# A change to a kernel

A Trainium2 kernel in Tile. Each change is traced through the code before it is run; then its result is given, and at the end why.

## The inputs

From the reference program:

~~~python
D_MODEL = 2048
BATCH = 1
SEQ = 256
DEPTH = 1
DEC_BATCH = 8
DEC_SEQ = 8
PAST_LEN = 256
PAGE_SIZE = 128
N_MEM = 256
FOX_HEADS = 8
FOX_HEAD_DIM = 128
FOX_WIDTH = FOX_HEADS * FOX_HEAD_DIM
Q_BLOCK = 128
SSD_HEADS = 16
SSD_HEAD_DIM = 64
SSD_WIDTH = SSD_HEADS * SSD_HEAD_DIM
SSD_GROUPS = 2
SSD_HEADS_PER_GROUP = SSD_HEADS // SSD_GROUPS
SSD_STATE = 128
SSD_CHUNK = 128
CONV_WIDTH = 4
CONV_DIM = SSD_WIDTH + 2 * SSD_GROUPS * SSD_STATE
MIX_WIDTH = FOX_WIDTH + SSD_WIDTH
XATTN_HEADS = 4
XATTN_HEAD_DIM = 128
XATTN_WIDTH = XATTN_HEADS * XATTN_HEAD_DIM
D_FF = 5632
FFN_RESIDUAL = 0.5
EPS = 1e-6
IN_SPLITS = (FOX_WIDTH, 2 * FOX_WIDTH, 3 * FOX_WIDTH, 3 * FOX_WIDTH + FOX_HEADS,
             3 * FOX_WIDTH + FOX_HEADS + SSD_WIDTH,
             3 * FOX_WIDTH + FOX_HEADS + SSD_WIDTH + CONV_DIM)
IN_PROJ_WIDTH = IN_SPLITS[-1] + SSD_HEADS
kernel_name = "fox_ssd_parallel_heads_macaron_decode_step"
~~~

The reference program's inputs, by name, type and shape:

~~~text
x_prompt: float32 [1, 256, 2048]
x_sample: float32 [8, 8, 2048]
cache_fox_k: float32 [1, 20, 128, 8, 128]
cache_fox_v: float32 [1, 20, 128, 8, 128]
cache_fox_logf: float32 [1, 20, 128, 8]
cache_mem_k: float32 [1, 8, 256, 4, 128]
cache_mem_v: float32 [1, 8, 256, 4, 128]
state_ssm: float32 [1, 8, 16, 64, 128]
state_conv: float32 [1, 8, 3, 1536]
page_table: int32 [8, 2]
mem_prompt: float32 [1, 256, 2048]
ffn1_norm: float32 [1, 2048]
ffn1_w_gate: float32 [1, 2048, 5632]
ffn1_w_up: float32 [1, 2048, 5632]
ffn1_w_down: float32 [1, 5632, 2048]
mix_norm: float32 [1, 2048]
w_in: float32 [1, 2048, 5656]
fox_b_f: float32 [1, 8]
fox_q_norm: float32 [1, 128]
fox_k_norm: float32 [1, 128]
conv_w: float32 [1, 4, 1536]
conv_b: float32 [1, 1536]
ssd_dt_bias: float32 [1, 16]
ssd_A_log: float32 [1, 16]
ssd_D: float32 [1, 16]
ssd_out_norm: float32 [1, 1024]
w_out: float32 [1, 2048, 2048]
xattn_norm: float32 [1, 2048]
mem_norm: float32 [1, 2048]
xattn_w_q: float32 [1, 2048, 512]
xattn_w_kv: float32 [1, 2048, 1024]
xattn_q_norm: float32 [1, 128]
xattn_k_norm: float32 [1, 128]
xattn_w_o: float32 [1, 512, 2048]
ffn2_norm: float32 [1, 2048]
ffn2_w_gate: float32 [1, 2048, 5632]
ffn2_w_up: float32 [1, 2048, 5632]
ffn2_w_down: float32 [1, 5632, 2048]
~~~

## The kernel

This version passes the check below. Parts that the changes do not touch are left out, as marked.

~~~python
from contextlib import ExitStack
import numpy as np
import concourse.bass as bass
from concourse import mybir
F32 = mybir.dt.float32
F32R = mybir.dt.float32r
I32 = mybir.dt.int32
AF = mybir.ActivationFunctionType
ALU = mybir.AluOpType
AX = mybir.AxisListType
PSUM = bass.MemoryType.PSUM
P = 128
D = 2048
KD = D // P
TP = 256
TS = 64
T = TP + TS
DFF = 5632
NF = DFF // P
FC = 4
NCH = NF // FC
H = 8
B = 8
XH = 4
NH = 16
NMEM = 256
EPS = 1e-6
NEG = -1e30
SCALE = 128.0 ** -0.5
V_G1, V_GM, V_GX, V_GE, V_G2 = 0, 16, 32, 48, 64
V_FQ, V_FK, V_XQ, V_XK = 80, 81, 82, 83
V_CW, V_CB, V_D, V_GO = 84, 132, 144, 152
V_BIAS, V_AL = 160, 161
NV = 162
# ... lines 35 to 38 left out
def constants():
# ... lines 40 to 76 left out
    c1[:, C_BM:C_BM + 8] = np.where(np.arange(8)[None, :] == (i % 64 // 8)[:, None], 1.0, 0.0)
    return c0, c1, c2
class Layer:
    def __init__(self, ctx, tc, I, O):
        self.tc, self.nc, self.I, self.O = tc, tc.nc, I, O
        self.ctx = ctx
        self.slot, self.due, self.queue, self.at, self.regs = 0, {}, [], 0, {}
    def pool(self, name, bufs=1, side=None):
        return self.tc.tile_pool(name=name, bufs=bufs, side=side, reuse_waits="tile")
    def step(self, g):
        w = next(g, 0)
        if w:
            self.due.setdefault(self.slot + w, []).append(g)
    def spawn(self, g, after=1):
        self.due.setdefault(self.slot + after, []).append(g)
    def tick(self):
        self.slot += 1
        for g in self.due.pop(self.slot, []):
            self.step(g)
        if self.queue and self.slot >= self.at:
            gap, g = self.queue.pop(0)
            self.at = self.slot + gap
            self.step(g)
    def drain(self):
        while self.due or self.queue:
            self.tick()
    def unit(self, dram):
        nc, g = self.nc, self.g
        w = g.tile([P, 1024], F32, tag="wr", name="wr", bufs=WR_BUFS)
        nc.sync.dma_start(out=w, in_=dram)
        h = g.tile([P, 1024], F32R, tag="wh", name="wh", bufs=WH_BUFS)
        nc.scalar.copy(out=h, in_=w)
        l = g.tile([P, 1024], F32R, tag="wl", name="wl", bufs=WH_BUFS)
        nc.vector.tensor_tensor(out=l, in0=w, in1=h.bitcast(F32), op=ALU.subtract)
        return h, l
    def mm3(self, out, wh, wl, xh, xl, first, last):
        mm = self.nc.tensor.matmul
        mm(out=out, lhsT=wh, rhs=xh, start=first, stop=False)
        mm(out=out, lhsT=wh, rhs=xl, start=False, stop=False)
        mm(out=out, lhsT=wl, rhs=xh, start=False, stop=last)
    def dense(self, units, xh, xl, ks, n=T):
        ps = self.ps.tile([P, 512], F32, tag="mm", name="mm", bufs=2)
        if not isinstance(xh, list):
            xh, xl = [xh[:, k, :] for k in ks], [xl[:, k, :] for k in ks]
        i = 0
        for dram in units:
            h, l = self.unit(dram)
            for u in range(8):
                k = ks[i]
                self.mm3(ps[:, :n], h[:, u * P:(u + 1) * P], l[:, u * P:(u + 1) * P], xh[k], xl[k],
                         i == 0, i == len(ks) - 1)
                i += 1
            self.tick()
        return ps
    def small(self, cols=512, name="sm"):
        return self.ps.tile([P, cols], F32, tag="sm", name=name, bufs=4)
    def long(self, name):
        return self.ps.tile([P, 512], F32, tag="acc", name=name, bufs=2)
    def split(self, h, l, x, gain=None):
        nc = self.nc
        if gain is None:
            nc.scalar.copy(out=h, in_=x)
            nc.vector.tensor_tensor(out=l, in0=x, in1=h.bitcast(F32), op=ALU.subtract)
        else:
            nc.scalar.activation(out=h, in_=x, func=AF.Identity, scale=gain)
            nc.vector.scalar_tensor_tensor(out=l, in0=x, scalar=gain, in1=h.bitcast(F32), op0=ALU.mult,
                                           op1=ALU.subtract)
    def square_into(self, acc, x, first, n=T):
        nc = self.nc
        if first:
            nc.scalar.activation(out=acc, in_=x, func=AF.Square)
        else:
            s = self.g.tile([P, T], F32, tag="sq", name="sq", bufs=2)
            nc.scalar.activation(out=s[:, :n], in_=x, func=AF.Square)
            nc.gpsimd.tensor_tensor(out=acc, in0=acc, in1=s[:, :n], op=ALU.add)
    def rstd(self, acc, count, tag="r", n=T, pool=None):
        r = (pool or self.g).tile([P, T], F32, tag=tag, name=tag, bufs=1)
        self.spawn(self.rstd_steps(r, acc, count, n))
        return r
    def rstd_steps(self, r, acc, count, n):
        nc = self.nc
        ps = self.small(name="ssq")
        nc.tensor.matmul(out=ps[:, :n], lhsT=self.ones, rhs=acc, start=True, stop=True)
        nc.scalar.activation(out=r[:, :n], in_=ps[:, :n], func=AF.Sqrt, bias=self.eps, scale=1.0 / count)
        nc.vector.reciprocal(out=r[:, :n], in_=r[:, :n])
        yield 0
    def new_x(self, pool=None):
        g = self.g
        self.xh = (pool or g).tile([P, KD, T], F32R, tag="xa", name="xh")
        self.xl = g.tile([P, KD, T], F32R, tag="xb", name="xl")
        self.acc = g.tile([P, T], F32, tag="acc", name="acc", bufs=2)
    def feed(self, m, x, gain):
        self.split(self.xh[:, m, :], self.xl[:, m, :], x, self.vec[:, gain + m:gain + m + 1])
        self.square_into(self.acc, x, m == 0)
    def ffn(self, x, wgu, wd, finish):
        nc = self.nc
        r = self.rstd(self.acc, D)
        xh, xl = self.xh, self.xl
        with self.pool("ffn", 2) as fp:
            def down(c, hh, hl):
                for mp in range(8):
                    h, l = self.unit(wd[c, mp])
                    for m2 in range(2):
                        m = 2 * mp + m2
                        ps = self.small()
                        for k in range(FC):
                            o = (m2 * FC + k) * P
                            self.mm3(ps[:, :T], h[:, o:o + P], l[:, o:o + P], hh[:, k, :], hl[:, k, :], k == 0,
                                     k == FC - 1)
                        nc.vector.scalar_tensor_tensor(out=x[:, m, :], in0=ps[:, :T], scalar=0.5, in1=x[:, m, :],
                                                       op0=ALU.mult, op1=ALU.add)
                        if c == NCH - 1:
                            finish(m)
            prev = None
            for c in range(NCH):
                hh = fp.tile([P, FC, T], F32R, tag="hh", name="hh")
                hl = fp.tile([P, FC, T], F32R, tag="hl", name="hl")
                for j in range(FC):
                    m = c * FC + j
                    pg = self.dense([wgu[0][m, 0], wgu[0][m, 1]], xh, xl, range(KD))
                    a = fp.tile([P, T], F32, tag="a", name="a")
                    nc.vector.tensor_tensor(out=a, in0=pg[:, :T], in1=r, op=ALU.mult)
                    nc.scalar.activation(out=a, in_=a, func=AF.Silu)
                    pu = self.dense([wgu[1][m, 0], wgu[1][m, 1]], xh, xl, range(KD))
                    u = fp.tile([P, T], F32, tag="u", name="u")
                    nc.vector.tensor_tensor(out=u, in0=pu[:, :T], in1=r, op=ALU.mult)
                    nc.vector.tensor_tensor(out=u, in0=u, in1=a, op=ALU.mult)
                    self.split(hh[:, j, :], hl[:, j, :], u)
                if prev is not None:
                    down(*prev)
                prev = (c, hh, hl)
            down(*prev)
    def gates_in(self, ps, r):
        u = self.h.tile([P, T], F32, tag="v", name="u", bufs=2)[:48]
        self.nc.vector.tensor_tensor(out=u, in0=ps[:48, :T], in1=r[:48], op=ALU.mult)
        return u
    def gates(self, u):
        nc, m = self.nc, self.h
        vec, sgn = self.vec, self.sgn
        R = 48
        tb = m.tile([P, 2], F32, tag="tb", name="tb")
        nc.vector.tensor_tensor(out=tb[:R, 0:1], in0=vec[:R, V_BIAS:V_BIAS + 1], in1=sgn[:R], op=ALU.mult)
        nc.scalar.activation(out=tb[32:48, 1:2], in_=vec[32:48, V_AL:V_AL + 1], func=AF.Exp)
        nc.vector.tensor_scalar(out=u, in0=u, scalar1=sgn[:R], scalar2=tb[:R, 0:1], op0=ALU.mult, op1=ALU.add)
        e = m.tile([P, T], F32, tag="qk", name="e", bufs=4)[:R]
        nc.vector.scalar_tensor_tensor(out=e, in0=u, scalar=-1.0, in1=u, op0=ALU.mult, op1=ALU.max)
        nc.scalar.activation(out=e, in_=e, func=AF.Exp, scale=-1.0)
        yield 2
        s = m.tile([P, T], F32, tag="qk", name="s", bufs=4)[:R]
# ... lines 226 to 229 left out
        s2 = m.tile([P, T], F32, tag="qk", name="s2", bufs=4)[:R]
# ... lines 231 to 243 left out
        lg = self.h.tile([P, T], F32, tag="qk", name="lg", bufs=4)
        nc.gpsimd.memset(lg[0:R], 0.0)
        nc.vector.tensor_scalar(out=lg[0:8], in0=u[0:8], scalar1=-1.0, scalar2=None, op0=ALU.mult)
        nc.sync.dma_start(out=self.O["logf"], in_=lg[0:8])
        for b in range(B):
            nc.sync.dma_start(out=self.lfp[8 * b:8 * b + 8, 256:264], in_=lg[0:8, TP + 8 * b:TP + 8 * b + 8])
        nc.vector.tensor_scalar(out=lg[32:48], in0=u[32:48], scalar1=tb[32:48, 1:2], scalar2=-1.0, op0=ALU.mult,
                                op1=ALU.mult)
        c2 = self.h.tile([P, T], F32, tag="v", name="c2", bufs=2)
# ... lines 253 to 259 left out
        for c in range(2):
            o = c * P
            nc.scalar.activation(out=st[96:112, o:o + P], in_=st[32:48, o:o + P], func=AF.Exp, scale=-1.0,
                                 bias=st[32:48, o + P - 1:o + P])
        av = st[32:48, TP:T].rearrange("p (b t) -> p b t", t=8)
        d = m.tile([P, B, 8], F32, tag="dts", name="dts")
        nc.vector.tensor_tensor(out=d[32:48], in0=av[:, :, 7:8].to_broadcast([16, B, 8]), in1=av, op=ALU.subtract)
        nc.scalar.activation(out=st[96:112, TP:T], in_=d[32:48].rearrange("p b t -> p (b t)"), func=AF.Exp)
        el = m.tile([P, 9], F32, tag="el", name="el")
        nc.scalar.activation(out=el[32:48, 0:1], in_=st[32:48, 255:256], func=AF.Exp)
        nc.scalar.activation(out=el[32:48, 1:9], in_=av[:, :, 7], func=AF.Exp)
        cd = m.tile([P, 9, 16], F32, tag="cdr", name="cdr")
        nc.vector.tensor_tensor(out=cd[32:48], in0=self.ident[32:48, 32:48].unsqueeze(1).to_broadcast([16, 9, 16]),
# ... lines 273 to 276 left out
        for k in range(3):
            n = P if k < 2 else TS
            nc.tensor.transpose(pt[:n, k * 112:(k + 1) * 112], st[0:112, k * P:k * P + n], self.ident[0:112, 0:112])
        nc.vector.tensor_copy(out=nt[:, 0:2, :], in_=pt[:, 0:224].rearrange("p (k c) -> p k c", k=2))
# ... lines 281 to 283 left out
        nc.vector.tensor_scalar(out=na[0:TS, 2, :], in0=nt[0:TS, 2, 32:48], scalar1=-1.0, scalar2=None, op0=ALU.mult)
        nc.scalar.activation(out=self.es[0:TS], in_=nt[0:TS, 2, 32:48], func=AF.Exp)
        pc = self.small(name="pcd")
        nc.tensor.matmul(out=pc[:, 0:144], lhsT=self.ones[32:48, :], rhs=cd[32:48].rearrange("p b h -> p (b h)"),
# ... lines 288 to 297 left out
        t = m.tile([P, 4, 8], F32, tag="ctt", name="ctt")
# ... lines 299 to 301 left out
    def conv(self, j, ps, r):
        nc, s, vec = self.nc, self.s, self.vec
        raw = s.tile([P, 347], F32, tag="raw", name="raw", bufs=2)
        pr = raw[:, 0:259]
        sm = raw[:, 259:347].rearrange("p (b t) -> p b t", t=11)
        nc.gpsimd.memset(raw[:, 0:3], 0.0)
        nc.gpsimd.tensor_copy(out=sm[:, :, 0:3], in_=self.spx[:, j, :, :])
        nc.vector.tensor_tensor(out=pr[:, 3:259], in0=ps[:, 0:TP], in1=r[:, 0:TP], op=ALU.mult)
        nc.vector.tensor_tensor(out=sm[:, :, 3:11], in0=ps[:, TP:T].rearrange("p (b t) -> p b t", t=8),
                                in1=r[:, TP:T].rearrange("p (b t) -> p b t", t=8), op=ALU.mult)
        nc.gpsimd.tensor_copy(out=self.cvo[:, j, 0, :], in_=pr[:, 256:259])
        nc.gpsimd.tensor_copy(out=self.cvo[:, j, 1:9, :], in_=sm[:, :, 8:11])
        a = s.tile([P, T], F32, tag="cva", name="cva", bufs=2)
        ap, as_ = a[:, 0:TP], a[:, TP:T].rearrange("p (b t) -> p b t", t=8)
        w = [vec[:, V_CW + 4 * j + i:V_CW + 4 * j + i + 1] for i in range(4)]
        cb = vec[:, V_CB + j:V_CB + j + 1]
        nc.vector.tensor_scalar(out=ap, in0=pr[:, 0:256], scalar1=w[0], scalar2=cb, op0=ALU.mult, op1=ALU.add)
        nc.vector.tensor_scalar(out=as_, in0=sm[:, :, 0:8], scalar1=w[0], scalar2=cb, op0=ALU.mult, op1=ALU.add)
        for i in range(1, 4):
            nc.vector.scalar_tensor_tensor(out=ap, in0=pr[:, i:i + 256], scalar=w[i], in1=ap, op0=ALU.mult,
                                           op1=ALU.add)
            nc.vector.scalar_tensor_tensor(out=as_, in0=sm[:, :, i:i + 8], scalar=w[i], in1=as_, op0=ALU.mult,
                                           op1=ALU.add)
        dst = self.xs[:, j, :] if j < 8 else self.bc[:, j - 8, :]
        nc.scalar.activation(out=dst, in_=a, func=AF.Silu)
    def blocks(self):
        return ((0, P), (P, P), (TP, TS))
    def bc_prep(self):
        nc, s = self.nc, self.s
        self.bn = s.tile([P, 2, 256], F32, tag="bn", name="bn")
        self.bs = s.tile([P, 256], F32, tag="bs", name="bs")
        for k, (o, n) in enumerate(self.blocks()):
            pt = self.small(name="ptb")
            for gr in range(2):
                nc.tensor.transpose(pt[:n, gr * P:(gr + 1) * P], self.bc[:, gr, o:o + n], self.ident)
            if k < 2:
                nc.scalar.copy(out=self.bn[:, k, :], in_=pt[:, 0:256])
            else:
                nc.scalar.copy(out=self.bs[0:TS], in_=pt[0:TS, 0:256])
                nc.scalar.copy(out=self.bs[TS:P], in_=pt[0:TS, 0:256])
        self.cb = s.tile([P, 2, T], F32, tag="cb", name="cb")
        self.cm, self.yo = [], []
        for gr in range(2):
            cm = s.tile([P, B, TS], F32, tag="cm", name="cm", bufs=2)
            nc.gpsimd.memset(cm, 0.0)
            self.cm.append(cm)
            dg = cm.rearrange("p b t -> p (b t)")
            dst = bass.AP(dg.tensor, dg.offset, [list(dg.ap[0]), [TS + 8, B], [1, 8]])
            nc.gpsimd.tensor_copy(out=dst, in_=self.bc[:, 2 + gr, TP:T].rearrange("p (b t) -> p b t", t=8))
        yield 1
        for gr in range(2):
# ... lines 353 to 358 left out
    def group(self, gr):
        nc, s = self.nc, self.s
        self.xdt = xdt = s.tile([P, 3, 512], F32, tag="xdt", name="xdt")
        for k, (o, n) in enumerate(self.blocks()):
            pt = self.small(name="ptx")
            for j in range(4):
# ... lines 365 to 370 left out
        for k, n in ((2, TS), (0, P), (1, P)):
            t = s.tile([P, 512], F32, tag="xde", name="xde", bufs=2)
            xe.append(t)
            nc.gpsimd.tensor_tensor(
                out=t[:n].rearrange("p (h q) -> p h q", q=64),
                in0=xdt[:n, k, :].rearrange("p (h q) -> p h q", q=64),
                in1=self.nt[:n, k, 96 + 8 * gr:104 + 8 * gr].unsqueeze(2).to_broadcast([n, 8, 64]), op=ALU.mult)
            if k == 2:
                self.xx = xx = s.tile([P, 512], F32R, tag="xx", name="xx")
                nc.scalar.copy(out=xx[0:TS], in_=t[0:TS])
                nc.vector.tensor_tensor(out=xx[TS:P], in0=t[0:TS], in1=xx[0:TS].bitcast(F32), op=ALU.subtract)
        yield 2
        sl = slice(gr * 512, (gr + 1) * 512)
        self.hs = hs = s.tile([P, 512], F32, tag="hs", name="hs")
        ps = self.small(name="pst")
        nc.tensor.matmul(out=ps, lhsT=self.bn[:, 0, gr * P:(gr + 1) * P], rhs=xe[1], start=True, stop=True)
        nc.scalar.copy(out=hs, in_=ps)
        h1 = s.tile([P, 512], F32, tag="xde", name="h1", bufs=2)
        nc.gpsimd.tensor_tensor(out=h1.rearrange("p (h q) -> p h q", q=64), in0=hs.rearrange("p (h q) -> p h q", q=64),
                                in1=self.cd[:, 0, 8 * gr:8 * gr + 8].unsqueeze(2).to_broadcast([P, 8, 64]),
                                op=ALU.mult)
        yield 1
        ps = self.small(name="pst")
        nc.tensor.matmul(out=ps, lhsT=self.bn[:, 1, gr * P:(gr + 1) * P], rhs=xe[2], start=True, stop=True)
        nc.vector.tensor_tensor(out=h1, in0=h1, in1=ps, op=ALU.add)
        nc.sync.dma_start(out=self.O["p_ssm"][:, sl], in_=h1)
    def sample_read(self, gr, b):
        nc, s = self.nc, self.s
        stt = s.tile([P, 512], F32, tag="ss", name="ss", bufs=5)
        nc.sync.dma_start(out=stt, in_=self.I["sst"][b, gr])
        yield 2
        if b == 0:
            self.pyo = self.long("pyo")
        nc.tensor.matmul(out=self.pyo[:TS], lhsT=self.cm[gr][:, b, :], rhs=stt, start=b == 0, stop=b == B - 1)
        gs = slice(gr * P, (gr + 1) * P)
        mask = self.c1[:, C_BM + b:C_BM + b + 1]
        bh = s.tile([P, P], F32R, tag="bh", name="bh", bufs=2)
        bl = s.tile([P, P], F32R, tag="bl", name="bl", bufs=2)
# ... lines 409 to 411 left out
        sv = stt.rearrange("p (h q) -> p h q", q=64)
        nc.gpsimd.tensor_tensor(
            out=sv, in0=sv, in1=self.cd[:, 1 + b, 8 * gr:8 * gr + 8].unsqueeze(2).to_broadcast([P, 8, 64]),
            op=ALU.mult)
        yield 1
        ps = self.small(name="pss")
# ... lines 418 to 421 left out
        if b == B - 1:
            yo = s.tile([P, 512], F32, tag="cm", name="yo", bufs=2)
# ... lines 424 to 428 left out
    def ssd_heads(self, j):
        nc, s = self.nc, self.s
        gr = j // 4
        e = s.tile([P, P], F32, tag="ebc", name="ebc", bufs=2)
        ws = []
        for hh in range(2):
# ... lines 435 to 438 left out
            w = s.tile([P, T], F32, tag="w", name="w", bufs=4)
# ... lines 440 to 455 left out
        py = self.small(name="py")
# ... lines 457 to 468 left out
    def gate(self, j, ps, r, between=None):
        nc = self.nc
        z = self.f.tile([P, T], F32, tag="z", name="z", bufs=2)
        nc.vector.tensor_tensor(out=z, in0=ps[:, :T], in1=r, op=ALU.mult)
        if between:
            between()
        nc.scalar.activation(out=z, in_=z, func=AF.Silu)
        y = self.xs[:, j, :]
        nc.vector.tensor_tensor(out=y, in0=y, in1=z, op=ALU.mult)
    def head_norms(self, vs, gains, outs, n=T):
        nc = self.nc
        pss = self.small(name="pss4")
        for i, v in enumerate(vs):
            s = self.g.tile([P, T], F32, tag="sq", name="sq", bufs=2)
# ... lines 483 to 486 left out
        rr = self.g.tile([P, T], F32, tag="sq", name="rr", bufs=2)
# ... lines 488 to 497 left out
    def softmax_rows(self, pool, x, n, tag):
        nc = self.nc
        mx = pool.tile([P, 4], F32, tag=tag + "mx", name=tag + "mx", bufs=2)
        for i, (src, dst) in enumerate(x):
            nc.vector.tensor_reduce(out=mx[:, i:i + 1], in_=src, axis=AX.X, op=ALU.max, negate=True)
        for i, (src, dst) in enumerate(x):
            nc.scalar.activation(out=dst, in_=src, func=AF.Exp, bias=mx[:, i:i + 1], accum_out=mx[:, 2 + i:3 + i])
        nc.vector.reciprocal(out=mx[:, 2:2 + len(x)], in_=mx[:, 2:2 + len(x)])
        for i, (src, dst) in enumerate(x):
            nc.vector.tensor_scalar(out=dst, in0=dst, scalar1=mx[:, 2 + i:3 + i], scalar2=None, op0=ALU.mult)
    def fox_heads(self, hs, qk, vv):
        gk = self.vec[:, V_FK:V_FK + 1]
        yield from self.head_norms(qk, (self.gq, gk, self.gq, gk), qk)
        yield 1
        for n, h in enumerate(hs):
            self.spawn(self.fox_prompt(h, qk[2 * n], qk[2 * n + 1], vv[n]), 1 + 2 * n)
    def fox_prompt(self, h, q, k, v):
# ... lines 515 to 521 left out
        vn = m.tile([P, TP], F32, tag="vn", name="vn", bufs=2)
# ... lines 523 to 530 left out
        l = m.tile([P, 384], F32, tag="l", name="l", bufs=2)
# ... lines 532 to 541 left out
        p = m.tile([P, 384], F32, tag="pt", name="pt", bufs=1)
# ... lines 543 to 548 left out
    def fox_past(self):
        nc, m = self.nc, self.m
        ix = m.tile([P, 2], I32, tag="ix", name="ix")
        pt = self.I["pt"]
        nc.gpsimd.dma_start(out=ix[0:64], in_=bass.AP(pt.tensor, pt.offset, [[2, 8], [0, 8], [1, 2]]))
        fx = m.tile([P, 2], F32, tag="fx", name="fx")
# ... lines 555 to 557 left out
        for j in range(2):
            iu = m.tile([P, 1], mybir.dt.uint32, tag="iu%d" % j, name="iu")
# ... lines 560 to 562 left out
    def page(self, b, j):
        if (b, j) not in self.regs:
            self.regs[b, j] = self.nc.sync.value_load(self.pgs[0:1, 2 * b + j:2 * b + j + 1], min_val=0,
                                                      max_val=self.npool - 1)
        return self.regs[b, j]
    def fox_unit(self, u):
# ... lines 569 to 573 left out
        def load_k(i):
            t = f.tile([P, 4, 264], F32, tag="kt", name="kt", bufs=4)
            for j in range(2):
                nc.sync.dma_start(
                    out=t[:, :, j * P:(j + 1) * P],
                    in_=self.I["ck"][bass.ds(self.page(b0 + i, j), 1), :, hf * 512:(hf + 1) * 512].rearrange(
                        "o d (h s) -> d (o h) s", h=4))
            o = 8 * (b0 + i)
            nc.gpsimd.tensor_copy(out=t[:, :, 256:264], in_=self.ks[:, hs, o:o + 8])
            kt.append(t)
        def load_v(i):
            t = f.tile([P, 2, 512], F32, tag="vt", name="vt", bufs=4)
            for j in range(2):
                nc.sync.dma_start(out=t[:, j, :], in_=self.I["cv"][bass.ds(self.page(b0 + i, j), 1), hf].rearrange(
                    "o s c -> s (o c)"))
            vp.append(t)
# ... lines 590 to 611 left out
        l = f.tile([P, 264], F32, tag="ls", name="ls", bufs=1)
# ... lines 613 to 615 left out
        pe = f.tile([P, 8, 8], F32, tag="pe", name="pe", bufs=1)
# ... lines 617 to 643 left out
        os_ = f.tile([P, P], F32, tag="os", name="os", bufs=1)
# ... lines 645 to 652 left out
    def mixer(self, x1):
        nc, I, O, vec = self.nc, self.I, self.O, self.vec
        xh, xl = self.xh, self.xl
        r = self.rstd(self.acc, D)
        with self.pool("m") as m:
            self.m = m
            self.c1 = m.tile([P, NC1], F32, tag="c1", name="c1")
            nc.scalar.dma_start(out=self.c1, in_=I["c1"])
            self.gq = m.tile([P, 1], F32, tag="gq", name="gq")
            nc.vector.tensor_scalar(out=self.gq, in0=vec[:, V_FQ:V_FQ + 1], scalar1=SCALE, scalar2=None, op0=ALU.mult)
            self.rowh = m.tile([P, 1], F32, tag="rowh", name="rowh")
            nc.scalar.dma_start(out=self.rowh[0:64], in_=I["rowh"])
            self.pgs = m.tile([1, 16], I32, tag="pgs", name="pgs")
            nc.scalar.dma_start(out=self.pgs, in_=I["pt"].rearrange("a b -> (a b)").unsqueeze(0))
            self.npool = I["ck"].shape[0]
            self.xs = m.tile([P, 8, T], F32, tag="xs", name="xs")
            self.fh = m.tile([P, H, T], F32R, tag="fh", name="fh")
            self.fl = m.tile([P, H, T], F32R, tag="fl", name="fl")
            self.qs = m.tile([P, H, TS], F32, tag="qs", name="qs")
            self.ks = m.tile([P, H, TS], F32, tag="ks", name="ks")
            self.vs = m.tile([P, H, P], F32, tag="vs", name="vs")
            self.acy = m.tile([P, T], F32, tag="acy", name="acy")
            self.st = m.tile([P, T], F32, tag="st", name="st")
            self.hl = m.tile([P, T], F32R, tag="hl", name="hl")
            self.nt = m.tile([P, 3, 112], F32, tag="nt", name="nt")
            self.na = m.tile([P, 3, 16], F32, tag="na", name="na")
            self.es = m.tile([P, 16], F32, tag="es", name="es")
            self.cd = m.tile([P, 9, 16], F32, tag="cdb", name="cdb")
            self.ct = m.tile([P, 4], F32, tag="ct", name="ct")
            self.lfp = m.tile([P, 264], F32, tag="lfp", name="lfp")
            self.cp = m.tile([P, 264], F32, tag="cp", name="cp")
# ... lines 684 to 686 left out
            def proj(i):
                return self.dense([I["win"][i, 0], I["win"][i, 1]], xh, xl, range(KD))
            def heads(pr):
                qk, vv = [], []
                for h in (2 * pr, 2 * pr + 1):
                    for n in range(3):
                        p = proj(13 + 3 * h + n)
                        t = hp.tile([P, T], F32, tag="qk" if n < 2 else "v", name="qkv", bufs=4 if n < 2 else 2)
                        nc.vector.tensor_tensor(out=t, in0=p[:, :T], in1=r, op=ALU.mult)
                        (qk if n < 2 else vv).append(t)
                    nc.sync.dma_start(out=O["fox_v"][h], in_=t)
                self.spawn(self.fox_heads((2 * pr, 2 * pr + 1), qk, vv))
            with self.pool("h") as hp:
                self.h = hp
                with self.pool("s") as s:
                    self.s = s
                    self.bc = s.tile([P, 4, T], F32, tag="bc", name="bc")
                    self.spx = s.tile([P, 12, B, 3], F32, tag="spx", name="spx")
                    nc.scalar.dma_start(out=self.spx, in_=I["scv"])
                    self.cvo = s.tile([P, 12, 9, 3], F32, tag="cvo", name="cvo")
# ... lines 707 to 724 left out
                with self.pool("f") as f:
                    self.f = f
                    self.qm = f.tile([P, 16, 32], F32, tag="qm", name="qm")
                    self.ptm = f.tile([P, 2, 16, 32], F32, tag="ptm", name="ptm")
                    self.pnm = f.tile([P, 4, P], F32, tag="pnm", name="pnm")
# ... lines 730 to 734 left out
                    s0 = f.tile([P, 2, 4, T], F32R, tag="s0", name="s0")
                    s1 = [None]
                    def split_y(j):
                        if j == 4:
                            s1[0] = self.g.tile([P, 2, 8, T], F32R, tag="xb", name="s1")
                        t = s0 if j < 4 else s1[0]
                        self.split(t[:, 0, j % 4, :], t[:, 1, j % 4, :], self.xs[:, j, :],
                                   vec[:, V_GO + j:V_GO + j + 1])
# ... lines 743 to 753 left out
                    yh = [(s0 if j < 4 else s1[0])[:, 0, j % 4, :] for j in range(8)]
                    yl = [(s0 if j < 4 else s1[0])[:, 1, j % 4, :] for j in range(8)]
                    ry = self.rstd(self.acy, 1024, tag="ry", pool=m)
                    self.x = x = self.g.tile([P, KD, T], F32, tag="xa", name="x2")
                    for k in range(0, KD, 4):
                        nc.scalar.dma_start(out=x[:, k:k + 4, :], in_=x1[k:k + 4].rearrange("k p t -> p k t"))
                    for mm in range(KD):
                        ps = self.dense([I["wo"][1, mm]], yh, yl, range(8))
                        t = f.tile([P, T], F32, tag="z", name="ot", bufs=2)
                        nc.vector.tensor_tensor(out=t, in0=ps[:, :T], in1=ry, op=ALU.mult)
                        nc.vector.tensor_tensor(out=x[:, mm, :], in0=x[:, mm, :], in1=t, op=ALU.add)
                    print("left", len(self.queue), len(self.due), self.slot)
                    self.drain()
            self.xr = self.tc.tile_pool(name="xr", bufs=1, side="right")
            self.xrp = self.xr.__enter__()
            self.mpc = self.tc.tile_pool(name="mem", bufs=1, side="right")
            self.mp = self.mpc.__enter__()
            self.new_x(self.xrp)
            for mm in range(KD):
                ps = self.dense([I["wo"][0, mm]], self.fh, self.fl, range(8))
                nc.vector.tensor_tensor(out=x[:, mm, :], in0=x[:, mm, :], in1=ps[:, :T], op=ALU.add)
                self.feed(mm, x[:, mm, :], V_GX)
                if mm % 4 == 0:
                    self.memory(mm // 4)
    def memory(self, q):
        nc, a = self.nc, self.mp
        if q == 0:
            self.mh = a.tile([P, KD, NMEM], F32R, tag="mh", name="mh")
            self.ml = a.tile([P, KD, NMEM], F32R, tag="ml", name="ml")
            self.macc = a.tile([P, NMEM], F32, tag="macc", name="macc")
        t = a.tile([P, 4, NMEM], F32, tag="mraw", name="mraw", bufs=1)
        nc.scalar.dma_start(out=t, in_=self.I["mem"][:, 4 * q:4 * q + 4, :])
        for i in range(4):
            k = 4 * q + i
            self.split(self.mh[:, k, :], self.ml[:, k, :], t[:, i, :], self.vec[:, V_GE + k:V_GE + k + 1])
            self.square_into(self.macc, t[:, i, :], k == 0, NMEM)
    def memory_rms(self, a):
        nc, acc = self.nc, self.macc
        self.mr = self.rstd(acc, D, tag="rm", n=NMEM, pool=a)
        self.mc = a.tile([P, 2], F32, tag="mc", name="mc")
        yield 1
        pm = self.small(name="pmr")
        for i in range(2):
            nc.tensor.matmul(out=pm[:, i:i + 1], lhsT=acc[:, i * P:(i + 1) * P], rhs=self.ones[:, 0:1], start=True,
                             stop=True)
        nc.scalar.activation(out=self.mc, in_=pm[:, 0:2], func=AF.Sqrt, bias=self.eps, scale=1.0 / D)
        nc.vector.reciprocal(out=self.mc, in_=self.mc)
    def x_sample(self, a, gi):
        nc = self.nc
        mk, mv = [], []
        def load_k(b4):
            kt = a.tile([P, 1024], F32, tag="mkv", name="mk", bufs=5)
            nc.sync.dma_start(out=kt, in_=self.I["mk"][4 * gi + b4])
            mk.append(kt.rearrange("d (h s) -> d h s", h=XH))
        def load_v(b4):
            vt = a.tile([P, 1024], F32, tag="mkv", name="mv", bufs=5)
            nc.sync.dma_start(out=vt, in_=self.I["mv"][4 * gi + b4])
            mv.append(vt)
        for b4 in range(4):
            load_k(b4)
        qm, ptm = self.xqm, self.xptm
        yield 1
        for b4 in range(4):
            dg = qm[:, b4 * 4:b4 * 4 + 4, :].rearrange("p h c -> p (h c)")
            dst = bass.AP(dg.tensor, dg.offset, [list(dg.ap[0]), [40, 4], [1, 8]])
            o = TP + (4 * gi + b4) * 8
            nc.gpsimd.tensor_copy(out=dst, in_=self.xq[:, :, o:o + 8])
        yield 1
        sc = self.long("xsc")
# ... lines 823 to 828 left out
        l = a.tile([P, NMEM], F32, tag="xl", name="xl", bufs=2)
# ... lines 830 to 842 left out
        for bb in range(2):
            for j in range(2):
                for h in range(XH):
                    for b4 in (2 * bb, 2 * bb + 1):
                        o = j * 512 + h * P
                        nc.tensor.matmul(out=po[32 * b4:32 * b4 + 32, 0:P], lhsT=ptm[:, j, b4 * 4 + h, :],
                                         rhs=mv[b4][:, o:o + P], start=h == 0 and j == 0,
                                         stop=h == XH - 1 and j == 1)
            if bb == 0:
                load_v(2)
                load_v(3)
                yield 1
        os_ = a.tile([P, P], F32, tag="xos", name="xos", bufs=1)
# ... lines 856 to 860 left out
        for b4 in range(4):
            o = TP + (4 * gi + b4) * 8
            self.split(self.ah[:, :, o:o + 8], self.al[:, :, o:o + 8], src[:, b4])
    def x_scores(self, a, h):
        nc = self.nc
# ... lines 866 to 869 left out
        l = a.tile([P, 512], F32, tag="xpl", name="xpl", bufs=2)
# ... lines 871 to 877 left out
        p = a.tile([P, 2, TP], F32, tag="xppt", name="xppt", bufs=XH)
        nc.scalar.copy(out=p.rearrange("p j t -> p (j t)"), in_=pt)
        self.pp[h] = p
    def x_values(self, h, p):
        nc = self.nc
        po = self.small(name="xpv")
        for j in range(2):
            nc.tensor.matmul(out=po[:, 0:TP], lhsT=self.vm[:, j, h * P:(h + 1) * P], rhs=p[:, j, :], start=j == 0,
                             stop=j == 1)
        self.split(self.ah[:, h, 0:TP], self.al[:, h, 0:TP], po[:, 0:TP])
    def cross(self):
        nc, I, O, vec, x = self.nc, self.I, self.O, self.vec, self.x
        xh, xl = self.xh, self.xl
        r = self.rstd(self.acc, D)
        with self.pool("xa") as a:
            gq = a.tile([P, 1], F32, tag="xgq", name="xgq")
            nc.vector.tensor_scalar(out=gq, in0=vec[:, V_XQ:V_XQ + 1], scalar1=SCALE, scalar2=None, op0=ALU.mult)
            gk = vec[:, V_XK:V_XK + 1]
            self.xq = xq = a.tile([P, XH, T], F32, tag="xq", name="xq")
            self.km = km = a.tile([P, XH, NMEM], F32, tag="km", name="km")
            self.vm = vm = a.tile([P, 2, 512], F32, tag="vm", name="vm")
            self.ah = a.tile([P, XH, T], F32R, tag="ah", name="ah")
            self.al = a.tile([P, XH, T], F32R, tag="al", name="al")
            self.xqm = a.tile([P, 16, 32], F32, tag="xqm", name="xqm")
            self.xptm = a.tile([P, 2, 16, 32], F32, tag="xptm", name="xptm")
            nc.gpsimd.memset(self.xqm, 0.0)
            nc.gpsimd.memset(self.xptm, 0.0)
            for _ in self.memory_rms(a):
                pass
            for h in range(XH):
                ps = self.dense([I["wq"][h, 0], I["wq"][h, 1]], xh, xl, range(KD))
                nc.vector.tensor_tensor(out=xq[:, h, :], in0=ps[:, :T], in1=r, op=ALU.mult)
            self.spawn(self.head_norms([xq[:, h, :] for h in range(XH)], [gq] * XH, [xq[:, h, :] for h in range(XH)]))
            self.spawn(self.x_sample(a, 0), 1)
            self.spawn(self.x_sample(a, 1), 6)
            for h in range(XH):
                ps = self.dense([I["wk"][h, 0], I["wk"][h, 1]], self.mh, self.ml, range(KD), NMEM)
                nc.vector.tensor_tensor(out=km[:, h, :], in0=ps[:, :NMEM], in1=self.mr[:, :NMEM], op=ALU.mult)
            self.spawn(self.head_norms([km[:, h, :] for h in range(XH)], [gk] * XH, [km[:, h, :] for h in range(XH)],
# ... lines 917 to 920 left out
            ps = [self.ps.tile([P, 512], F32, tag="mm", name="mmv", bufs=2) for _ in range(2)]
            for u in range(8):
                wh, wl = self.unit(I["wv"][u])
                for k2 in range(2):
                    k = 2 * u + k2
                    sl = slice(k2 * 512, (k2 + 1) * 512)
                    for i in range(2):
                        ts = slice(i * P, (i + 1) * P)
                        mm = nc.tensor.matmul
                        mm(out=ps[i], lhsT=self.mh[:, k, ts], rhs=wh[:, sl], start=k == 0, stop=False)
                        mm(out=ps[i], lhsT=self.mh[:, k, ts], rhs=wl[:, sl], start=False, stop=False)
                        mm(out=ps[i], lhsT=self.ml[:, k, ts], rhs=wh[:, sl], start=False, stop=k == KD - 1)
                self.tick()
            for h in range(XH):
                nc.sync.dma_start(out=O["mem_k"][h], in_=km[:, h, :])
            for i in range(2):
                nc.vector.tensor_scalar(out=vm[:, i, :], in0=ps[i], scalar1=self.mc[:, i:i + 1], scalar2=None,
                                        op0=ALU.mult)
                nc.sync.dma_start(out=O["mem_v"][i * P:(i + 1) * P, :], in_=vm[:, i, :])
            self.drain()
            for h in range(XH):
                self.x_values(h, self.pp[h])
            self.new_x(self.xrp)
            for mp in range(8):
                wh, wl = self.unit(I["wx"][mp])
                for m2 in range(2):
                    m = 2 * mp + m2
                    ps = self.small()
                    for k in range(XH):
                        o = (m2 * XH + k) * P
                        self.mm3(ps[:, :T], wh[:, o:o + P], wl[:, o:o + P], self.ah[:, k, :], self.al[:, k, :], k == 0,
                                 k == XH - 1)
                    nc.vector.tensor_tensor(out=x[:, m, :], in0=x[:, m, :], in1=ps[:, :T], op=ALU.add)
                    self.feed(m, x[:, m, :], V_G2)
    def run(self):
        tc, nc, I, O = self.tc, self.nc, self.I, self.O
        ctx = self.ctx
        self.g = g = ctx.enter_context(self.pool("g"))
        self.ps = ctx.enter_context(tc.tile_pool(name="ps", bufs=1, space=PSUM))
        self.c0 = c0 = g.tile([P, NC0], F32, tag="c0", name="c0")
        self.vec = g.tile([P, NV], F32, tag="vec", name="vec")
        self.ident = c0[:, C_ID:C_ID + P]
        self.ones = c0[:, C_ONE:C_ONE + P]
        self.eps = c0[:, C_EPS:C_EPS + 1]
        self.sgn = c0[:, C_SGN:C_SGN + 1]
        x1 = nc.dram_tensor("x1_scratch", (KD, P, T), F32, kind="Internal").ap()
        self.new_x()
        with self.pool("x1") as xpool:
            x = xpool.tile([P, KD, T], F32, tag="x", name="x")
            nc.sync.dma_start(out=self.vec, in_=I["vec"])
            for k0, k1 in ((0, 2), (2, 6), (6, 11), (11, 16)):
                nc.sync.dma_start(out=x[:, k0:k1, :], in_=I["x"][:, k0:k1, :])
            nc.scalar.dma_start(out=c0, in_=I["c0"])
            self.sel = g.tile([P, 28], F32R, tag="sel", name="sel")
            nc.vector.tensor_copy(out=self.sel, in_=c0[:, C_S2:C_S2 + 28])
            zero = g.tile([P, T], F32, tag="sq", name="zero", bufs=2)
            self.rs = g.tile([P, T], F32R, tag="rs", name="rs")
            nc.gpsimd.memset(zero, 0.0)
            nc.gpsimd.tensor_copy(out=self.rs, in_=zero)
            def finish(m):
                nc.scalar.dma_start(out=x1[m], in_=x[:, m, :])
                if m == 0:
                    self.new_x()
                self.feed(m, x[:, m, :], V_GM)
            for k in range(KD):
                self.split(self.xh[:, k, :], self.xl[:, k, :], x[:, k, :], self.vec[:, V_G1 + k:V_G1 + k + 1])
            for k in range(KD):
                self.square_into(self.acc, x[:, k, :], k == 0)
            self.ffn(x, (I["f1g"], I["f1u"]), I["f1d"], finish)
        self.mixer(x1)
        x = self.x
        self.cross()
        self.mpc.__exit__(None, None, None)
        def out(m):
            nc.scalar.dma_start(out=O["y"][m], in_=x[:, m, :])
        self.ffn(x, (I["f2g"], I["f2u"]), I["f2d"], out)
        self.xr.__exit__(None, None, None)
def build(tc, I, O):
    with ExitStack() as ctx:
        Layer(ctx, tc, I, O).run()
WR_BUFS, WH_BUFS = 3, 3
def lay_cols(w):
    k, m = w.shape
    return np.ascontiguousarray(w.reshape(k // P, P, m // P, P).transpose(2, 1, 0, 3).reshape(m // P, P, -1, 1024).transpose(0, 2, 1, 3))
def lay_down(w):
    return np.ascontiguousarray(w.reshape(NCH, FC, P, 8, 2, P).transpose(0, 3, 2, 4, 1, 5).reshape(NCH, 8, P, 1024))
def cols(v):
    return v.reshape(-1, P).T
def prepare(x_prompt, x_sample, cache_fox_k, cache_fox_v, cache_fox_logf, cache_mem_k, cache_mem_v, state_ssm,
            state_conv, page_table, mem_prompt, ffn1_norm, ffn1_w_gate, ffn1_w_up, ffn1_w_down, mix_norm, w_in,
            fox_b_f, fox_q_norm, fox_k_norm, conv_w, conv_b, ssd_dt_bias, ssd_A_log, ssd_D, ssd_out_norm, w_out,
            xattn_norm, mem_norm, xattn_w_q, xattn_w_kv, xattn_q_norm, xattn_k_norm, xattn_w_o, ffn2_norm,
            ffn2_w_gate, ffn2_w_up, ffn2_w_down):
    c = np.ascontiguousarray
    I = {}
    xx = np.concatenate([x_prompt[0], x_sample.reshape(TS, D)])
    I["x"] = c(xx.T.reshape(KD, P, T).transpose(1, 0, 2))
    vec = np.zeros((P, NV), np.float32)
    for o, v in ((V_G1, ffn1_norm), (V_GM, mix_norm), (V_GX, xattn_norm), (V_GE, mem_norm), (V_G2, ffn2_norm)):
        vec[:, o:o + KD] = cols(v[0])
    for o, v in ((V_FQ, fox_q_norm), (V_FK, fox_k_norm), (V_XQ, xattn_q_norm), (V_XK, xattn_k_norm)):
        vec[:, o] = v[0]
    vec[:, V_CW:V_CW + 48] = conv_w[0].reshape(4, 12, P).transpose(2, 1, 0).reshape(P, 48)
    vec[:, V_CB:V_CB + 12] = cols(conv_b[0])
    vec[:, V_D:V_D + 8] = cols(np.repeat(ssd_D[0], 64))
    vec[:, V_GO:V_GO + 8] = cols(ssd_out_norm[0])
    vec[0:8, V_BIAS] = fox_b_f[0]
    vec[32:48, V_BIAS] = ssd_dt_bias[0]
    vec[32:48, V_AL] = ssd_A_log[0]
    I["vec"] = vec
    I["c0"], I["c1"], I["c2"] = constants()
    I["rowh"] = (np.arange(64) % 8).astype(np.float32)[:, None]
    for n, g, u, d in (("f1", ffn1_w_gate, ffn1_w_up, ffn1_w_down), ("f2", ffn2_w_gate, ffn2_w_up, ffn2_w_down)):
        I[n + "g"], I[n + "u"], I[n + "d"] = lay_cols(g[0]), lay_cols(u[0]), lay_down(d[0])
    w = w_in[0]
    q, k, v, f, z, xbc, dt = np.split(w, [1024, 2048, 3072, 3080, 4104, 5640], axis=1)
    fd = np.zeros((D, P), np.float32)
    fd[:, 0:8], fd[:, 32:48] = f, dt
    order = [fd] + [xbc[:, j * P:(j + 1) * P] for j in (8, 9, 10, 11, 0, 1, 2, 3, 4, 5, 6, 7)]
    for h in range(H):
        order += [t[:, h * P:(h + 1) * P] for t in (q, k, v)]
    I["win"] = lay_cols(np.concatenate(order + [z], axis=1))
    I["wo"] = c(w_out[0].reshape(2, 8, P, KD, P).transpose(0, 3, 2, 1, 4).reshape(2, KD, P, 1024))
    I["pt"] = c(page_table)
    npool = cache_fox_k.shape[1]
    I["ck"] = c(cache_fox_k[0].transpose(0, 3, 2, 1).reshape(npool, P, 1024))
    I["cv"] = c(cache_fox_v[0].reshape(npool, P, 2, 512).transpose(0, 2, 1, 3))
    I["clf"] = c(cache_fox_logf[0].transpose(0, 2, 1).reshape(npool * H, P))
    I["sst"] = c(state_ssm[0].reshape(B, 2, 512, P).transpose(0, 1, 3, 2))
    I["scv"] = c(state_conv[0].reshape(B, 3, 12, P).transpose(3, 2, 0, 1))
    I["mem"] = c(mem_prompt[0].T.reshape(KD, P, NMEM).transpose(1, 0, 2))
    I["mk"] = c(cache_mem_k[0].transpose(0, 3, 2, 1).reshape(B, P, XH * NMEM))
    I["mv"] = c(cache_mem_v[0].reshape(B, 2, P, 512).transpose(0, 2, 1, 3).reshape(B, P, 1024))
    I["wq"] = lay_cols(xattn_w_q[0])
    I["wk"] = lay_cols(xattn_w_kv[0][:, 0:512])
    I["wv"] = c(xattn_w_kv[0][:, 512:].reshape(8, 2, P, 512).transpose(0, 2, 1, 3).reshape(8, P, 1024))
    I["wx"] = c(xattn_w_o[0].reshape(4, P, 8, 2, P).transpose(2, 1, 3, 0, 4).reshape(8, P, 1024))
    return I
OUTS = {"y": (KD, P, T), "fox_k": (H, P, T), "fox_v": (H, P, T), "logf": (8, T), "p_ssm": (P, 1024),
        "s_ssm": (B, 2, P, 512), "conv": (P, 12, 9, 3), "mem_k": (XH, P, NMEM), "mem_v": (NMEM, 512)}
def finish(o):
    c = np.ascontiguousarray
    y = o["y"].transpose(2, 0, 1).reshape(T, D)
# ... lines 1064 to 1075 left out
    mv = c(o["mem_v"].reshape(NMEM, XH, P))[None, None]
    return (hp, hs, res["p_fox_k"], res["p_fox_v"], p_lf, p_ssm, c(cv[0])[None, None], mk, mv, res["s_fox_k"],
            res["s_fox_v"], s_lf, s_ssm, c(cv[1:])[None])
def kernel(**inputs):
    import concourse.bacc as bacc
    import concourse.tile as tile
    from concourse.bass_utils import run_bass_kernel_spmd
    arrays = prepare(**{k: np.asarray(v) for k, v in inputs.items()})
    nc = bacc.Bacc("TRN2", target_bir_lowering=False, num_devices=1)
    I = {n: nc.dram_tensor(n + "_in", a.shape, mybir.dt.from_np(a.dtype), kind="ExternalInput").ap()
         for n, a in arrays.items()}
    O = {n: nc.dram_tensor(n + "_out", s, F32, kind="ExternalOutput").ap() for n, s in OUTS.items()}
    with tile.TileContext(nc) as tc:
        build(tc, I, O)
    r = run_bass_kernel_spmd(nc, [{n + "_in": a for n, a in arrays.items()}], core_ids=[0])
    return finish({n: r.results[0][n + "_out"] for n in OUTS})
~~~

## The check

Each version is built for the chip and then run in the instruction-level simulator with its race detector on. The run must end, and the outputs must be finite and agree with the reference within bounds. A version can fail by a data race, a semaphore race, a deadlock, NaN or inf, wrong values, a read of memory that it has not written, or a refusal by the build. The simulator fills memory that was never written with NaN and refuses most reads of bytes that still belong to an earlier tile. Tile gives a tile its slot at its first write; tiles of one tag take their slots in the order in which the code first writes them, while other ready work may be reordered; a deadlock over slots is found when the kernel is built. The race detector takes semaphore waits and drains, with what follows from them, as order. Queue order serves between TensorE's matmuls and transposes, except in the row-tile case below; on another engine it does not order a compute instruction's write after an earlier compute instruction's read, whatever the distance. It also counts as data races, when nothing orders them, two engines on one PSUM bank and 32-partition quadrant, reads included; two matmuls from different row tiles of one tiling mode into one bank and quadrant; and two Pool instructions in which different Q7 cores both read or both write the same 16 partitions, the cores being counted from each operand's start partition. A wait on an engine's compute instruction covers its earlier compute instructions. Most reads of SBUF or PSUM bytes last written under another tensor's name are refused, padding included.

## Change 1, to the kernel above

~~~diff
--- before.py
+++ after.py
@@ -100,10 +100,13 @@
     def drain(self):
         while self.due or self.queue:
             self.tick()
+    def load(self, dram):
+        w = self.g.tile([P, 1024], F32, tag="wr", name="wr", bufs=WR_BUFS)
+        self.nc.sync.dma_start(out=w, in_=dram)
+        return w
     def unit(self, dram):
         nc, g = self.nc, self.g
-        w = g.tile([P, 1024], F32, tag="wr", name="wr", bufs=WR_BUFS)
-        nc.sync.dma_start(out=w, in_=dram)
+        w = self.load(dram)
         h = g.tile([P, 1024], F32R, tag="wh", name="wh", bufs=WH_BUFS)
         nc.scalar.copy(out=h, in_=w)
         l = g.tile([P, 1024], F32R, tag="wl", name="wl", bufs=WH_BUFS)
@@ -114,6 +117,20 @@
         mm(out=out, lhsT=wh, rhs=xh, start=first, stop=False)
         mm(out=out, lhsT=wh, rhs=xl, start=False, stop=False)
         mm(out=out, lhsT=wl, rhs=xh, start=False, stop=last)
+    def first(self, ws, xh, xl, prepare):
+        nc, g = self.nc, self.g
+        ps = self.ps.tile([P, 512], F32, tag="mm", name="mm", bufs=2)
+        for i, w in enumerate(ws):
+            h = g.tile([P, 1024], F32R, tag="wh", name="wh", bufs=WH_BUFS)
+            l = g.tile([P, 1024], F32R, tag="wl", name="wl", bufs=WH_BUFS)
+            for u in range(8):
+                k, c = 8 * i + u, slice(u * P, (u + 2) * P)
+                prepare(k)
+                if u % 2 == 0:
+                    self.split(h[:, c], l[:, c], w[:, c])
+                self.mm3(ps[:, :T], h[:, u * P:(u + 1) * P], l[:, u * P:(u + 1) * P], xh[:, k, :], xl[:, k, :],
+                         k == 0, k == KD - 1)
+        return ps
     def dense(self, units, xh, xl, ks, n=T):
         ps = self.ps.tile([P, 512], F32, tag="mm", name="mm", bufs=2)
         if not isinstance(xh, list):
@@ -168,7 +185,7 @@
     def feed(self, m, x, gain):
         self.split(self.xh[:, m, :], self.xl[:, m, :], x, self.vec[:, gain + m:gain + m + 1])
         self.square_into(self.acc, x, m == 0)
-    def ffn(self, x, wgu, wd, finish):
+    def ffn(self, x, wgu, wd, finish, pg=None):
         nc = self.nc
         r = self.rstd(self.acc, D)
         xh, xl = self.xh, self.xl
@@ -193,7 +210,8 @@
                 hl = fp.tile([P, FC, T], F32R, tag="hl", name="hl")
                 for j in range(FC):
                     m = c * FC + j
-                    pg = self.dense([wgu[0][m, 0], wgu[0][m, 1]], xh, xl, range(KD))
+                    if m or pg is None:
+                        pg = self.dense([wgu[0][m, 0], wgu[0][m, 1]], xh, xl, range(KD))
                     a = fp.tile([P, T], F32, tag="a", name="a")
                     nc.vector.tensor_tensor(out=a, in0=pg[:, :T], in1=r, op=ALU.mult)
                     nc.scalar.activation(out=a, in_=a, func=AF.Silu)
@@ -967,9 +985,17 @@
         self.new_x()
         with self.pool("x1") as xpool:
             x = xpool.tile([P, KD, T], F32, tag="x", name="x")
-            nc.sync.dma_start(out=self.vec, in_=I["vec"])
-            for k0, k1 in ((0, 2), (2, 6), (6, 11), (11, 16)):
-                nc.sync.dma_start(out=x[:, k0:k1, :], in_=I["x"][:, k0:k1, :])
+            warm = g.tile([P, T], F32, tag="sq", name="warm", bufs=2)
+            nc.gpsimd.memset(warm[:, 0:1], 0.0)
+            nc.scalar.activation(out=warm[:, 0:1], in_=warm[:, 0:1], func=AF.Identity)
+            nc.sync.dma_start(out=x[:, 0:1, :], in_=I["x"][:, 0:1, :])
+            nc.scalar.dma_start(out=self.vec, in_=I["vec"])
+            ws = [self.load(I["f1g"][0, 0])]
+            nc.sync.dma_start(out=x[:, 1:4, :], in_=I["x"][:, 1:4, :])
+            nc.sync.dma_start(out=x[:, 4:8, :], in_=I["x"][:, 4:8, :])
+            ws.append(self.load(I["f1g"][0, 1]))
+            nc.sync.dma_start(out=x[:, 8:12, :], in_=I["x"][:, 8:12, :])
+            nc.sync.dma_start(out=x[:, 12:16, :], in_=I["x"][:, 12:16, :])
             nc.scalar.dma_start(out=c0, in_=I["c0"])
             self.sel = g.tile([P, 28], F32R, tag="sel", name="sel")
             nc.vector.tensor_copy(out=self.sel, in_=c0[:, C_S2:C_S2 + 28])
@@ -982,11 +1008,11 @@
                 if m == 0:
                     self.new_x()
                 self.feed(m, x[:, m, :], V_GM)
-            for k in range(KD):
-                self.split(self.xh[:, k, :], self.xl[:, k, :], x[:, k, :], self.vec[:, V_G1 + k:V_G1 + k + 1])
+            pg = self.first(ws, self.xh, self.xl, lambda k: self.split(
+                self.xh[:, k, :], self.xl[:, k, :], x[:, k, :], self.vec[:, V_G1 + k:V_G1 + k + 1]))
             for k in range(KD):
                 self.square_into(self.acc, x[:, k, :], k == 0)
-            self.ffn(x, (I["f1g"], I["f1u"]), I["f1d"], finish)
+            self.ffn(x, (I["f1g"], I["f1u"]), I["f1d"], finish, pg)
         self.mixer(x1)
         x = self.x
         self.cross()
~~~

### Trace

1. The diff, hunk by hunk.
 - `load` is new: it takes a `wr` tile (`WR_BUFS` = 3) and fills it by a sync DMA. `unit` now calls it.
 - `first` is new: one `mm` PSUM tile (bufs=2), a `wh` and a `wl` tile per weight tile, splits of 256 columns, and `mm3` for k = 0..15.
 - `ffn` gains the parameter `pg=None`, and its gate `dense` is guarded by `if m or pg is None`.
 - `run` gets a `warm` tile (tag `sq`, bufs=2) with a memset and an activation; `vec` moves to the scalar queue; `x` loads in pieces 0:1, 1:4, 4:8, 8:12, 12:16; two `wr` loads are interleaved.
 - `run` replaces the split loop by `first` with a lambda, and passes `pg` to the first `ffn`.

2. `load` and `unit`. The tile call, tag, shape and DMA are the old ones, only moved into a helper. `unit` then writes `h` and `l` from the returned `w`, as before, so nothing changes for its callers.

3. `wr` slots. `ws` holds two of three slots, written by DMA before `first` runs. Their last readers are the splits inside `first`, which the code emits before any `unit` of `ffn`. The first `unit` takes the third slot and the second waits for `ws[0]`, whose readers depend only on its own DMA and on `wh`/`wl` slots. Is there a cycle? `first` uses two of three `wh` and `wl` slots, both fresh, so its splits wait for no later work. None is found.

4. Columns in `first`, by hand.
 - i=0, u=0: k=0, c=0:256. The split writes `h[:, 0:256]` and `l[:, 0:256]`, and `mm3` reads 0:128.
 - u=1: k=1, c=128:384, but `u % 2 == 0` is false, so c is unused; `mm3` reads 128:256, written at u=0.
 - u=6: the split writes 768:1024, and `mm3` reads 768:896.
 - u=7: `mm3` reads 896:1024, written at u=6. The slice 896:1152 is built but never used to index.
 - i=1, u=7: k=15, stop is true through `k == KD - 1`.
 Every column read has a writer ahead of it, and no index leaves the tile.

5. Operands of `xh` and `xl`. `prepare(k)` calls `split` on `xh[:, k, :]` and `xl[:, k, :]` with a gain column from `vec`, and `mm3` reads exactly slice k afterwards. Both splits write F32R SBUF tiles from ScalarE and VectorE, with F32 inputs. The gain is a [P, 1] pointer operand. The weight split has no gain and is the same copy-and-subtract pair as `unit`. These forms are legal.

6. PSUM group in `first`. Start is k == 0, on the first of 48 matmuls, and stop is on the last. All write `ps[:, :T]`, 320 fp32 columns, 1280 bytes, inside one 2 KiB bank. No second group opens in that bank. The Trainium skill's PSUM page says the first matmul of a group clears the bank's bits and the rest accumulate, which is what happens here.

7. Loads in `run`. The x pieces cover 0, 1–3, 4–7, 8–11 and 12–15, all 16 blocks without a gap. `vec` is written by the scalar DMA before the first split that reads it in code order, so Tile records the dependency. `c0` still loads before `sel`, and before any use of `ones` or `eps`.

8. `warm`. The memset writes `warm[:, 0:1]`, and the activation reads and writes that same column. The GpSimd to ScalarE edge is a tracked dependency. `zero` takes the other `sq` slot. Later `sq` tiles in `square_into` write the whole row `[:, :n]` before reading it, so bytes of `warm` are not read under another name. That place closes.

9. The skipped `dense` in `ffn`. What else did that call do? Its body ends each unit with `self.tick()`. Generators that were spawned run only from `tick`, through `for g in self.due.pop(self.slot, [])`. `first` has no `tick` at all. Is anything pending at that point?

10. `r = self.rstd(self.acc, D)` in `ffn` allocates the tile and does `self.spawn(self.rstd_steps(r, acc, count, n))`. With `self.slot` = 0, this puts the generator in `due[1]`. The writes of `r` are inside it: the `AF.Sqrt` activation into `r[:, :n]`, then the reciprocal. Neither is emitted until slot 1 is ticked.

11. Before the change, at c=0, j=0: gate `dense` with two units gives ticks 1 and 2. Tick 1 emits the ones-matmul, the Sqrt and the reciprocal, and the read of `r` follows.
 After it, at m=0: `if m or pg is None` evaluates to `0 or False`, so the `dense` is skipped. The next instructions are the tile `a` and `nc.vector.tensor_tensor(out=a, in0=pg[:, :T], in1=r, op=ALU.mult)`. `self.slot` is still 0 and `due[1]` still holds the generator.

12. Could another line tick or write `r` between? `square_into` writes `acc` and `sq` tiles only. `self.pool("ffn", 2)` and the `hh`, `hl` tile calls emit no step. The tag `r` has bufs=1 and this is its first tile in the kernel, so no earlier tile even put data there. The first tick comes in the `pu` `dense`, after its first unit, and there `rstd_steps` writes `r`. By code order that is a write after the read, so Tile would order it behind the read rather than ahead of it.

13. Later trips. At m=1, `if m` is true, the `dense` runs, and `r` is by then written, so only the m=0 gate is hit. For the second `ffn`, `pg` is None, so m=0 takes the `dense` and its ticks precede the read. The fault is confined to the first FFN's first gate block, but it lies on every schedule.

14. Weighing. Slots, columns, the PSUM group, loads and `warm` close. What remains is certain: the VectorE multiply at m=0 reads `r` with no writer ahead of it. Tile gives a slot at first write, so the read may already be rejected while building, or be met as never-written (NaN) bytes. In either case it is a read of unwritten memory, met ahead of any NaN in an output. The forecast is a failure as a read of memory never written, with a refusal by the builder as the lesser alternative.

Verdict before the run: it reads memory that it has not written, or goes out of bounds (chance of passing: 2 in 100).

### Result

The version read memory that it had not written, or went out of bounds.

~~~text
RuntimeError: Attempt to read data for sbuf tensor r_237 (id: 37) accessed memory that's uninitialized
~~~

## Trying a fix

Steps 9 to 12 found this fault. The message's `r_237` is the tile that `rstd` names `r`: its writer waits in `due[1]` when `pg[:, :T]` is multiplied by it at m=0. The id 37 adds nothing. The skipped `dense` must leave one tick behind.

~~~diff
--- before.py
+++ after.py
@@ -213,4 +213,6 @@
                     if m or pg is None:
                         pg = self.dense([wgu[0][m, 0], wgu[0][m, 1]], xh, xl, range(KD))
+                    else:
+                        self.tick()
                     a = fp.tile([P, T], F32, tag="a", name="a")
                     nc.vector.tensor_tensor(out=a, in0=pg[:, :T], in1=r, op=ALU.mult)
~~~

The tick moves `slot` from 0 to 1 and emits the ones-matmul, the Sqrt and the reciprocal ahead of the multiply. Its PSUM tile has tag `sm`, not the `mm` slot that `pg` holds. The else branch runs once, at m=0 of the first FFN, where `queue` is empty. Later spawns count from the current slot, so losing one tick shifts nothing relative. A fault hidden behind the first in the reordered loads is the remaining risk. Chance of passing: 92 in 100.

The patched version passed the check.

The pass confirms that one tick ahead of the m=0 multiply cures the fault; the patched version was not run on a chip. The hunks for the loads, `warm` and `first` stay, though no run tested one alone. "must leave one tick behind" is too narrow: a tick right after `r = self.rstd(self.acc, D)` would also emit the writes of `r` ahead of the multiply (not run).

## Why change 1 failed

The rule, from the check's text, is that a version can fail by a read of memory that it has not written. Tile orders a read only behind writes that the code has already emitted. Before the change the gate `dense` of m=0 ticked twice ahead of the multiply and so protected it.

A chip would be harmed too (not run): by the code's order the first gate block would be scaled by leftover SBUF bytes, with no error to show for it.

The trace in hindsight. The forecast was right. Steps 9 to 12 decided it. The recounts hold: 48 matmuls, 320 columns in 1280 bytes, x pieces covering 16 blocks, two ticks per gate `dense`, two of three `wh` slots used by `first`. Step 14 left open whether the read "may already be rejected while building"; the run reported an uninitialized read, not a refusal by the builder, so that lesser alternative did not come about. The patched version passes with the hunks for `warm`, the loads and `first` unchanged, which supports the closings of steps 3 to 8 in the simulator only.

To carry over. When a change removes or bypasses a call that also advances a host-side scheduler such as `tick`, list the generators pending at that point and check that each tile they write is still written ahead of its first read in code order.
